# A change to a kernel

A Trainium2 kernel in Tile. Each change is traced through the code before it is run; then its result is given, and at the end why.

## The inputs

From the reference program:

~~~python
D_MODEL = 1024
BATCH = 1
SEQ = 256
DEPTH = 2
CHUNK = 64
N_MEM = 256
N_BRANCH = 5
BRANCH_WIDTH = D_MODEL // 2
N_HEADS = 4
HEAD_DIM = BRANCH_WIDTH // N_HEADS
SB_BLOCK = 128
GMLP_BLOCK = 128
GM_GROUPS = 4
CONV_WIDTH = 4
ROPE_BASE = 10000.0
EPS = 1e-6
kernel_name = "hybrid_stickbreak_mlstm_gmlp_retention_block"
_first_inputs = setup_inputs
_narrow_inputs = setup_inputs
~~~

The reference program's inputs, by name, type and shape:

~~~text
x: float32 [1, 256, 1024]
mem: float32 [1, 256, 1024]
positions: int32 [1, 256]
norm_pre: float32 [2, 1024]
norm_post: float32 [2, 1024]
w_in: float32 [2, 1024, 14344]
b_igate: float32 [2, 4]
b_fgate: float32 [2, 4]
conv_q: float32 [2, 4, 512]
conv_k: float32 [2, 4, 512]
gm_ln_g: float32 [2, 512]
gm_ln_b: float32 [2, 512]
gm_ws: float32 [2, 4, 128, 128]
gm_bs: float32 [2, 4, 128]
mem_norm: float32 [2, 1024]
w_mem_kv: float32 [2, 1024, 1024]
w_up: float32 [2, 5, 512, 1024]
w_out: float32 [2, 1024, 1024]
~~~

## The kernel

This version passes the check below. Parts that the changes do not touch are left out, as marked.

~~~python
from contextlib import ExitStack
import numpy as np
import concourse.bass as bass
import concourse.tile as tile
from concourse import mybir
from concourse._compat import with_exitstack
F32 = mybir.dt.float32
F32R = mybir.dt.float32r
I32 = mybir.dt.int32
AF = mybir.ActivationFunctionType
ALU = mybir.AluOpType
AX = mybir.AxisListType
PSUM = bass.MemoryType.PSUM
L, D, T, W, H, HD = 2, 1024, 256, 512, 4, 128
# ... lines 15 to 21 stand in the diff
            ml_q=2048, ml_k=2560, ml_v=3072, ml_o=3584, ml_z=4096, ml_if=4608,
            gm_u=4616, gm_v=5128, gm_z=5640,
            rt_q=6152, rt_k=6664, rt_v=7176, rt_z=7688,
            xa_q=8200, xa_z=8712, gates=9224)
SEQ_SECT = ["ml_v", "sb_q", "sb_k", "sb_v", "sb_z", "ml_q", "ml_k", "ml_z", "ml_o",
            "rt_q", "rt_k", "rt_v", "rt_z", "xa_q", "xa_z", "gm_u", "gm_v", "gm_z"]
BR = ["sb", "ml", "rt", "xa", "gm"]
UPN = dict(sb=0, ml=1, gm=2, rt=3, xa=4)
def chunk_list(l):
    out = [("mk", l, 0), ("mk", l, 1), ("mv", l, 0), ("mv", l, 1)]
    for s in SEQ_SECT:
        for c in range(2):
            out.append(("s", l, s, c))
    for b in BR:
        for dh in range(2):
            out += [("g", l, b, dh, 0), ("g", l, b, dh, 1), ("u", l, b, dh)]
    for kp in range(4):
        out.append(("o", l, kp))
    return out
CHUNKS = [c for l in range(L) for c in chunk_list(l)]
NPLAIN = sum(not (c[0] == "s" and c[2] == "ml_v" and c[3] == 1) for c in CHUNKS)
C_ID, C_TRIN, C_NEG, C_TRIC, C_ONE, C_INV, C_RET = 0, 128, 256, 384, 512, 640, 641
NCST = C_RET + H * 384
NVEC = 16 + 32
NROW = 3 * W + 2 * H
def constants():
    c = np.zeros((128, NCST), np.float32)
    i = np.arange(128)
    c[:, C_ID:C_ID + 128] = np.eye(128)
    c[:, C_TRIN:C_TRIN + 128] = -(i[:, None] >= i[None, :]).astype(np.float32)
    c[:, C_NEG:C_NEG + 128] = -1.0
    c[:, C_TRIC:C_TRIC + 128] = (i[:, None] <= i[None, :])
    c[:, C_ONE:C_ONE + 128] = 1.0
    half = HD // 2
    c[:, C_INV] = np.power(np.float32(10000.0), -(np.arange(half, dtype=np.float32) / np.float32(half)))[i % half]
    t = np.arange(T)
    for h in range(H):
        lg = np.log(1.0 - 2.0 ** (-5.0 - h))
        dec = np.exp(lg * np.abs(t[:, None] - t[None, :])) * ((t[:, None] // 64) <= (t[None, :] // 64)) * SCALE
        o = C_RET + h * 384
        c[:, o:o + 256] = dec[0:128, :]
        c[:, o + 256:o + 384] = dec[128:256, 128:256]
    return c
@with_exitstack
def hybrid_kernel(ctx: ExitStack, tc: tile.TileContext, x, mem, wpl, wmv, pos, vec, row, post, gmw, cst, out):
    nc = tc.nc
    act, dve, pool, pe = nc.scalar, nc.vector, nc.gpsimd, nc.tensor
    cp = ctx.enter_context(tc.tile_pool(name="cp", bufs=1))
    wp = ctx.enter_context(tc.tile_pool(name="wp", bufs=3))
    bp = ctx.enter_context(tc.tile_pool(name="bp", bufs=2))
    tp = ctx.enter_context(tc.tile_pool(name="tp", bufs=3))
    pa = ctx.enter_context(tc.tile_pool(name="pa", bufs=4, space=PSUM))
    pz = ctx.enter_context(tc.tile_pool(name="pz", bufs=4, space=PSUM))
    def fview(t):
        return t.bitcast(F32)
    def rsqrt(v, n, tag):
        y = tp.tile([128, n], F32, tag=tag + "y", name=tag + "y", bufs=2)
        pool.tensor_tensor(y, v, mhalf[:, 0:n], op=ALU.pow)
        return y
    raws, halves = {}, {}
    plain_idx = {}
    n = 0
    for ci, c in enumerate(CHUNKS):
        if c[0] == "s" and c[2] == "ml_v" and c[3] == 1:
            continue
        plain_idx[ci] = n
        n += 1
    def chunk_width(ci):
        return 2048 if ci in plain_idx else 2112
    def load(h, pieces=1):
        if h >= 2 * len(CHUNKS):
            return
        ci, s = divmod(h, 2)
        w = chunk_width(ci) // 2
        r = raws[h] = wp.tile([128, w], F32, tag="raw", name="raw", bufs=NRAW)
        src = wpl[plain_idx[ci]] if ci in plain_idx else wmv[CHUNKS[ci][1]]
# ... lines 98 to 104 stand in the diff
        w = chunk_width(hi_ // 2) // 2
        hi = wp.tile([128, w], F32R, tag="whi", name="whi", bufs=3)
        lo = wp.tile([128, w], F32R, tag="wlo", name="wlo", bufs=3)
        n = w // parts
        for p in range(parts):
            c = slice(p * n, (p + 1) * n)
# ... lines 111 to 117 stand in the diff
    xn = cp.tile([128, 2, D], F32, name="xn")
    ident = cs[:, C_ID:C_ID + 128]
    tri_r = cp.tile([128, 256], F32R, name="tri_r")
    tric = cs[:, C_TRIC:C_TRIC + 128]
    ones = cs[:, C_ONE:C_ONE + 128]
    cosT = cp.tile([128, T], F32, name="cosT")
    sinT = cp.tile([128, T], F32, name="sinT")
    rbm = cp.tile([128, T], F32, name="rbm")
    rcm = cp.tile([128, 2], F32, name="rcm")
    state = {}
    mhalf = cp.tile([128, 8], F32, name="mhalf")
    pool.memset(mhalf, -0.5)
    def vcol(l, o, n=1):
        return vecs[:, l * NVEC + o:l * NVEC + o + n]
    def bcast_col(ps, cols):
        for tb in range(2):
            pe.transpose(ps[:, tb * 128:(tb + 1) * 128], cols(tb).to_broadcast([128, 128]), ident)
    def mem_squares():
        src = state["mem"]
        sq = [bp.tile([128, 4, T], F32, tag="z", name="msq", bufs=2) for _ in range(2)]
        for i in range(2):
            act.activation(sq[i], src[:, 4 * i:4 * i + 4, :], AF.Square, scale=1.0 / 32.0)
        a, b = (t[:].rearrange("p a b -> p (a b)") for t in sq)
        dve.tensor_tensor(a, a, b, op=ALU.add)
        dve.tensor_tensor(a[:, 0:512], a[:, 0:512], a[:, 512:1024], op=ALU.add)
        dve.tensor_tensor(a[:, 0:256], a[:, 0:256], a[:, 256:512], op=ALU.add)
        state["msq"] = a
    def mem_rows():
        acc = state.pop("msq")
        ps = pz.tile([128, 512], F32, tag="sm", name="psn")
        for tb in range(2):
            pe.matmul(ps[:, tb:tb + 1], acc[:, tb * 128:(tb + 1) * 128], ones[:, 0:1], start=tb == 0, stop=tb == 1,
                      skip_group_check=True)
# ... lines 151 to 156 stand in the diff
    def row_rsqrt(src, tb):
        ss = tp.tile([128, 2], F32, tag="ss", name="ss", bufs=4)
        for i in range(2):
            sq = tp.tile([128, 512], F32, tag="t2", name="sq", bufs=5)
            act.activation(sq, src(i), AF.Square, scale=1.0 / 32.0, accum_out=ss[:, i:i + 1])
        v = tp.tile([128, 1], F32, tag="rv", name="rv", bufs=4)
        dve.scalar_tensor_tensor(v, ss[:, 0:1], EPS, ss[:, 1:2], op0=ALU.add, op1=ALU.add)
        return rsqrt(v[:], 1, f"n{tb}")
    def mm_proj(ps_ap, wh, wl, xh, xl, nk, first=True, last=True, start_bank=True):
        for k in range(nk):
            st = start_bank and first and k == 0
            pe.matmul(ps_ap, wh(k), xh(k), start=st, stop=False, skip_group_check=True)
            pe.matmul(ps_ap, wh(k), xl(k), start=False, stop=False, skip_group_check=True)
            pe.matmul(ps_ap, wl(k), xh(k), start=False, stop=last and k == nk - 1, skip_group_check=True)
    def half_proj(hi_, ps, xh, xl):
        hi, lo = halves.pop(hi_)
        s = hi_ % 2
        mm_proj(ps[:, s, :], lambda k: hi[:, k * 128:(k + 1) * 128], lambda k: lo[:, k * 128:(k + 1) * 128],
                xh, xl, KB, start_bank=s == 0)
    def half_vproj(hi_, pss, xh, xl, n):
        hi, lo = halves.pop(hi_)
        s = hi_ % 2
        for tb in range(2):
            for kk in range(4):
                k = 4 * s + kk
                a = xh(k)[:, tb * 128:(tb + 1) * 128]
                b = xl(k)[:, tb * 128:(tb + 1) * 128]
                ap, st = pss[tb]
                pe.matmul(ap, a, hi[:, kk * n:(kk + 1) * n], start=st and s == 0 and kk == 0, stop=False,
                          skip_group_check=True)
                pe.matmul(ap, a, lo[:, kk * n:(kk + 1) * n], start=False, stop=False, skip_group_check=True)
                pe.matmul(ap, b, hi[:, kk * n:(kk + 1) * n], start=False, stop=s == 1 and kk == 3,
                          skip_group_check=True)
    queue = []
    count = [0]
    done = set()
    def pop(n=1):
        for _ in range(n):
            if not queue:
                return
            u = queue[0]
            if isinstance(u, tuple):
                if u[0] not in done:
                    return
                u = u[1]
            queue.pop(0)
            u()
    def drain():
        while queue:
            k = len(queue)
            pop()
            assert len(queue) < k
    def step(mm, evac=None, units=1):
        h = count[0]
        count[0] += 1
        split(h + 2)
        mm(h)
        if evac:
            evac()
        pop(units)
    def first_halves(ps, xk):
        w = [raws.pop(0), raws.pop(1)]
        for k in range(KB):
            for s in range(2):
                o = (k % 4) * 256 + s * 128
                pe.matmul(ps[:, s, :], w[k // 4][:, o:o + 128], xk(k), start=k == 0 and s == 0,
                          stop=k == KB - 1, skip_group_check=True)
        count[0] = 2
    def whole_half(h, ps, xk):
        w = raws.pop(h)
        for k in range(KB):
            pe.matmul(ps[:, h % 2, :], w[:, k * 128:(k + 1) * 128], xk(k), start=h % 2 == 0 and k == 0,
                      stop=k == KB - 1, skip_group_check=True)
    def rope_tables(posb):
        pf = tp.tile([128, T], F32, tag="t2", name="pf", bufs=5)
        act.copy(tri_r, cs[:, C_TRIN:C_TRIN + 256])
        ang = tp.tile([128, T], F32, tag="t2", name="ang", bufs=5)
        nn = tp.tile([128, T], F32, tag="t2", name="nn", bufs=5)
        dve.tensor_copy(pf, posb)
        dve.tensor_scalar(ang, pf, cs[:, C_INV:C_INV + 1], None, op0=ALU.mult)
        two_pi = 2.0 * np.pi
        magic = 12582912.0
        dve.tensor_scalar(nn, ang, 1.0 / two_pi, magic, op0=ALU.mult, op1=ALU.add)
        dve.tensor_scalar(nn, nn, -magic, None, op0=ALU.add)
        c1 = 6.25
        c2 = 17.0 / 512.0
        c3 = two_pi - c1 - c2
        for c in (c1, c2, c3):
            dve.scalar_tensor_tensor(ang, nn, -c, ang, op0=ALU.mult, op1=ALU.add)
        lim = float(np.nextafter(np.float32(np.pi), np.float32(0)))
        dve.tensor_scalar(ang, ang, lim, -lim, op0=ALU.min, op1=ALU.max)
        act.activation(sinT, ang, AF.Sin)
        act.activation(ang, ang, AF.Abs)
        hp = tp.tile([128, 1], F32, tag="hp", name="hp", bufs=1)
        dve.memset(hp, float(np.float32(np.pi / 2)))
        act.activation(cosT, ang, AF.Sin, scale=-1.0, bias=hp)
    state = {}
    def mem_load(first=False):
        t = bp.tile([128, KB + KB * T], F32, tag="merged", name="memT", bufs=1)
        state["mem"] = t[:, KB:].rearrange("p (k t) -> p k t", k=KB)
        state["mem_g"] = t[:, 0:KB]
        if first:
            return t
        nc.sync.dma_start(state["mem"], mem[:, KB:].rearrange("p (k t) -> p k t", k=KB))
    def mem_gain():
        src, gain = state["mem"], state["mem_g"]
        g = [bp.tile([128, 4, T], F32, tag=n, name="mg", bufs=2) for n in "qk"]
        state["mh"] = [bp.tile([128, 4, T], F32R, tag="yhi", name="mh", bufs=3) for _ in range(2)]
        state["ml"] = [bp.tile([128, 4, T], F32R, tag="ylo", name="ml", bufs=3) for _ in range(2)]
        for k in range(KB):
            dve.tensor_scalar(g[k // 4][:, k % 4, :], src[:, k, :], gain[:, k:k + 1], None, op0=ALU.mult)
        for k in range(KB):
            hi, lo = state["mh"][k // 4][:, k % 4, :], state["ml"][k // 4][:, k % 4, :]
            act.activation(hi, src[:, k, :], AF.Copy, scale=gain[:, k:k + 1])
            dve.tensor_tensor(lo, g[k // 4][:, k % 4, :], fview(hi), op=ALU.subtract)
        return lambda k: g[k // 4][:, k % 4, :]
    def mem_split(l):
        src = state["mem"]
        state["mh"] = [bp.tile([128, 4, T], F32R, tag="yhi", name="mh", bufs=3) for _ in range(2)]
        state["ml"] = [bp.tile([128, 4, T], F32R, tag="ylo", name="ml", bufs=3) for _ in range(2)]
        def u(i):
            for k in (2 * i, 2 * i + 1):
                hi, lo = state["mh"][k // 4][:, k % 4, :], state["ml"][k // 4][:, k % 4, :]
                act.activation(hi, src[:, k, :], AF.Copy, scale=vcol(l, 8 + k))
                dve.scalar_tensor_tensor(lo, src[:, k, :], vcol(l, 8 + k), fview(hi), op0=ALU.mult,
                                         op1=ALU.subtract)
        return [lambda i=i: u(i) for i in range(4)]
    def x_norm_units(l):
        p = {}
        def u0(tb):
            r = row_rsqrt(lambda i: xn[:, tb, i * 512:(i + 1) * 512], tb)
            if tb == 0:
                p["x"] = bp.tile([128, 2, D], F32, tag="merged", name="xr", bufs=1)
            dve.tensor_scalar(p["x"][:, tb, :], xn[:, tb, :], r, None, op0=ALU.mult)
        def u1():
            state["hh"] = cp.tile([128, KB, T], F32R, tag="hh", name="hh")
            state["hl"] = cp.tile([128, KB, T], F32R, tag="hl", name="hl")
        def u2(i):
            ps = pz.tile([128, 2, T], F32, tag="sm", name="psh")
            for j in range(2):
                for tb in range(2):
                    k = 2 * i + j
                    pe.transpose(ps[:, j, tb * 128:(tb + 1) * 128], p["x"][:, tb, k * 128:(k + 1) * 128], ident)
            for j in range(2):
                k = 2 * i + j
                hi, lo = state["hh"][:, k, :], state["hl"][:, k, :]
# ... lines 303 to 309 stand in the diff
        mv = state["mv"] = [bp.tile([128, 2, W], F32R, tag=n, name=n, bufs=1) for n in ("mvh", "mvl")]
        mk.append(bp.tile([128, H, T], F32, tag="gate", name="mk", bufs=2))
        mv.append(bp.tile([128, 2, W], F32, tag="gate", name="mv", bufs=2))
        def evac(c, ps):
            dve.tensor_tensor(mk[2][:, 2 * c:2 * c + 2, :], ps,
                              rbm[:].unsqueeze(1).to_broadcast([128, 2, T]), op=ALU.mult)
        for c in range(2):
            if l == 0:
                ps = pa.tile([128, 2, T], F32, tag="acc", name="psk")
            else:
# ... lines 320 to 337 stand in the diff
                for f in late:
                    f()
                evac(c, ps)
        for c in range(2):
            ps = pa.tile([128, 2, T], F32, tag="acc", name="psv")
            for s in range(2):
                def evac():
                    a = mv[2][:, :, c * T:(c + 1) * T]
                    for tb in range(2):
                        act.activation(a[:, tb, :], ps[:, tb, :], AF.Copy, scale=rcm[:, tb:tb + 1])
                step(lambda h: half_vproj(h, [(ps[:, 0, :], True), (ps[:, 1, :], False)], mh, ml, T),
                     evac if s else None, units.pop(0))
    def mkv_split_units():
        def u(hi, lo, a):
            act.copy(hi, a)
            dve.tensor_tensor(lo, a, fview(hi), op=ALU.subtract)
        return [lambda m=m, s=s: u(*(a[:, s, :] for a in state[m]))
                for m, n in (("mk", 2), ("mv", 1)) for s in (slice(0, n), slice(n, 2 * n))]
    def layer(l):
        rowb = cp.tile([128, NROW], F32, tag="rowb", name="rowb", bufs=1)
        nc.sync.dma_start(rowb, row[l:l + 1, :].to_broadcast([128, NROW]))
        gw = cp.tile([128, H, 128], F32, tag="gw", name="gw", bufs=1)
        nc.sync.dma_start(gw, gmw[l])
        lng = rowb[:, 0:W]
        lnb = rowb[:, W:2 * W]
        gbs = rowb[:, 2 * W:3 * W].rearrange("p (g q) -> p g q", g=H)
        bif = rowb[:, 3 * W:3 * W + 2 * H]
        pool.memset(gw[64:128, :, 0:64], 0.0)
        hh, hl = state["hh"], state["hl"]
        xh = lambda k: hh[:, k, :]
        xl = lambda k: hl[:, k, :]
        t = {}
        psc = {}
        def proj(c, evac):
            ps = pa.tile([128, 2, T], F32, tag="acc", name="psp")
            step(lambda h: half_proj(h, ps, xh, xl))
            step(lambda h: half_proj(h, ps, xh, xl), lambda: evac(c, ps))
        def vproj(c, evac):
            ps = pa.tile([128, 2, T], F32, tag="acc", name="psp")
            f = lambda h: half_vproj(h, [(ps[:, 0, :], True), (ps[:, 1, :], False)], xh, xl, T)
            step(f)
            step(f, lambda: evac(c, ps))
        def copy_to(name, scale=None):
            t[name] = bp.tile([128, H, T], F32, tag=name[3:], name=name, bufs=2)
            def evac(c, ps):
                if scale is None:
                    act.copy(t[name][:, 2 * c:2 * c + 2, :], ps)
                else:
                    act.activation(t[name][:, 2 * c:2 * c + 2, :], ps, AF.Copy, scale=scale)
            return evac
        def vcopy_to(name):
            t[name] = bp.tile([128, 2, W], F32, tag="v", name=name, bufs=2)
            def evac(c, ps):
                act.copy(t[name][:, :, c * T:(c + 1) * T], ps)
            return evac
        def silu_to(name):
            t[name] = bp.tile([128, H, T], F32, tag="z", name=name, bufs=2)
            def evac(c, ps):
                th = tp.tile([128, 2, T], F32, tag="t2", name="th", bufs=5)
                act.activation(th, ps, AF.Tanh, scale=0.5)
                dve.scalar_tensor_tensor(t[name][:, 2 * c:2 * c + 2, :], th, 1.0, ps, op0=ALU.add, op1=ALU.mult)
            return evac
        def y_tiles(b):
            t["y1" + b] = False
            t["yh" + b] = bp.tile([128, H, T], F32R, tag="yhi", name="yh", bufs=3)
            t["yl" + b] = bp.tile([128, H, T], F32R, tag="ylo", name="yl", bufs=3)
        def y_split(b, y, hp):
            t["y1" + b] = hp == 1
            s = slice(2 * hp, 2 * hp + 2)
            act.copy(t["yh" + b][:, s, :], y)
            dve.tensor_tensor(t["yl" + b][:, s, :], y, fview(t["yh" + b][:, s, :]), op=ALU.subtract)
        def y_from(b, ps, z, hp):
            if hp == 0:
                y_tiles(b)
            y = tp.tile([128, 2, T], F32, tag="t2", name="y", bufs=5)
            dve.tensor_tensor(y, ps, z[:, 2 * hp:2 * hp + 2, :], op=ALU.mult)
            y_split(b, y, hp)
        def diag(tl):
            return tl.rearrange("p (b q) -> p b q", b=3)[:, 0:3:2, :]
        def sb_units():
# ... lines 418 to 460 left out
            def u3(g):
                po = pz.tile([128, 2, T], F32, tag="sm", name="pso")
                v, w = t["sb_v"], wt.pop(g)
# ... lines 464 to 510 left out
        def ml_gate_units():
# ... lines 512 to 543 left out
            def m4():
                ps = pz.tile([128, 512], F32, tag="sm", name="psm")
                for tb in range(2):
                    pe.transpose(ps[:, tb * 4:tb * 4 + 4], t["M"][:, tb * 128:(tb + 1) * 128], cs[0:4, C_ID:C_ID + 4])
# ... lines 548 to 556 left out
        def ml_v_section():
# ... lines 558 to 560 left out
            def evac(c, ps):
                act.copy(v[:, :, 2 * c:2 * c + 2, 0:HD],
                         ps.rearrange("p a (h d) -> p a h d", h=2))
            vproj(0, evac)
# ... lines 565 to 575 left out
        def ml_raw(name):
            t[name] = bp.tile([128, H, T + 3], F32, tag=name[3:], name=name, bufs=2)
            pool.memset(t[name][:, :, 0:3], 0.0)
            def evac(c, ps):
                act.copy(t[name][:, 2 * c:2 * c + 2, 3:T + 3], ps)
            return evac
# ... lines 582 to 609 left out
        def ml_units():
# ... lines 611 to 636 left out
            def u2(h):
                v = t["ml_v"]
                o = natural_av(P.pop(h), v[:, 0, h, :], v[:, 1, h, :], HD + 1)
# ... lines 640 to 643 left out
        def rope_to(name):
            dst = t[name] = bp.tile([128, H, T], F32, tag=name[3:], name=name, bufs=2)
            def evac(c, ps):
                mc = tp.tile([128, 2, T], F32, tag="t2", name="mc", bufs=5)
                ms = tp.tile([128, 2, T], F32, tag="t2", name="ms", bufs=5)
                dve.tensor_tensor(mc, ps, cosT[:].unsqueeze(1).to_broadcast([128, 2, T]), op=ALU.mult)
                dve.tensor_tensor(ms, ps, sinT[:].unsqueeze(1).to_broadcast([128, 2, T]), op=ALU.mult)
                for j in range(2):
                    r = slice(64 * j, 64 * j + 64)
                    dve.tensor_tensor(dst[0:64, 2 * c + j, :], mc[r, 0, :], ms[r, 1, :], op=ALU.subtract)
                    dve.tensor_tensor(dst[64:128, 2 * c + j, :], ms[r, 0, :], mc[r, 1, :], op=ALU.add)
            return evac
        def rt_units():
# ... lines 657 to 661 left out
            def u1(h):
                ps = scores(t["rt_q"], t["rt_k"], h)
                p = tp.tile([128, 384], F32, tag="pa", name="rp", bufs=3)
                dve.tensor_tensor(p, ps[:, 0:384], cs[:, C_RET + h * 384:C_RET + (h + 1) * 384], op=ALU.mult)
                P[h] = p
            def u2(h):
                v = t["rt_v"]
                s = slice(h * 128, (h + 1) * 128)
                o = natural_av(P.pop(h), v[:, 0, s], v[:, 1, s], HD)
# ... lines 671 to 673 left out
        def xa_q_to():
            q = t["xa_q"] = [bp.tile([128, H, T], F32R, tag=g, name="xa_q", bufs=2) for g in "qk"]
            def evac(c, ps):
                hi, lo = (a[:, 2 * c:2 * c + 2, :] for a in q)
                act.activation(hi, ps, AF.Copy, scale=SCALE)
                dve.scalar_tensor_tensor(lo, ps, SCALE, fview(hi), op0=ALU.mult, op1=ALU.subtract)
            return evac
        def xa_units():
            P, PT, po = {}, {}, {}
            def u1(h):
                ps = pz.tile([128, 2, T], F32, tag="sm", name="psx")
                for tb in range(2):
                    q = [a[:, h, tb * 128:(tb + 1) * 128] for a in t["xa_q"]]
                    k = [a[:, h, :] for a in state["mk"]]
# ... lines 688 to 702 left out
            def u2(h):
                p = P.pop(h)
# ... lines 705 to 713 left out
            def u3(h):
                pt = PT.pop(h)
                if h % 2 == 0:
                    po[0] = pz.tile([128, 2, T], F32, tag="sm", name="pso")
                for mb in range(2):
                    v = [a[:, mb, h * 128:(h + 1) * 128] for a in state["mv"]]
# ... lines 720 to 733 left out
        def gm_units():
# ... lines 735 to 755 left out
            def u3(hp):
                ps = pz.tile([128, 2, T], F32, tag="sm", name="psg2")
                first = True
                for j in range(2):
                    g = 2 * hp + j
                    for nb in range(2):
                        pe.matmul(ps[:, j, nb * 128:(nb + 1) * 128], t["gm_v"][:, nb, g * 128:(g + 1) * 128],
                                  gw[:, g, :], start=first, stop=(j, nb) == (1, 1), skip_group_check=True)
                        first = False
                a = tp.tile([128, 2, T], F32, tag="t2", name="gx", bufs=5)
                for j in range(2):
                    dve.tensor_tensor(a[:, j, :].rearrange("p (n q) -> p n q", n=2),
                                      ps[:, j, :].rearrange("p (n q) -> p n q", n=2),
                                      gbs[:, 2 * hp + j, :].unsqueeze(1).to_broadcast([128, 2, 128]), op=ALU.add)
# ... lines 770 to 776 left out
        def ml_o_to():
            t["ml_zo"] = t["ml_z"]
            def evac(c, ps):
                th = tp.tile([128, 2, T], F32, tag="t2", name="th", bufs=5)
                s = slice(2 * c, 2 * c + 2)
                act.activation(th, ps, AF.Tanh, scale=0.5)
                dve.tensor_scalar(th, th, 0.5, 0.5, op0=ALU.mult, op1=ALU.add)
                dve.tensor_tensor(t["ml_z"][:, s, :], t["ml_z"][:, s, :], th, op=ALU.mult)
            return evac
        def section(f, evac):
            f(0, evac)
            f(1, evac)
        def gated(units, i, flag):
            return units[:i] + [(flag, u) for u in units[i:]]
# ... lines 791 to 793 left out
        queue.extend(mkv_split_units())
        if l == 0:
            queue.append(lambda: rope_tables(state.pop("pos")))
# ... lines 797 to 799 left out
        queue.extend(ml_gate_units() + sb_units())
        section(proj, ml_raw("ml_q"))
        section(proj, ml_raw("ml_k"))
        queue.extend(conv_units("ml_q", 16) + conv_units("ml_k", 32) + ml_units())
        section(proj, silu_to("ml_z"))
        section(proj, ml_o_to())
        while len(queue) > 17:
            pop()
# ... lines 808 to 812 left out
        queue.extend(rt_units())
# ... lines 814 to 816 left out
        xu = xa_units()
        queue.extend(xu[:4])
        section(proj, gm_u_to())
        section(vproj, gm_v_to())
        section(proj, silu_to("gm_z"))
        gu = gm_units()
        queue.extend(gated(xu[4:], 0, "sb") + gated(gu, 3, "ml"))
        merged = bp.tile([128, KB, T], F32, tag="merged", name="merged", bufs=1)
        for bi, b in enumerate(BR):
            for dh in range(2):
                gt = bp.tile([128, 4, T], F32, tag="gate", name="gate", bufs=2)
                for c in range(2):
                    proj(c, lambda c, ps: act.activation(gt[:, 2 * c:2 * c + 2, :], ps, AF.Tanh, scale=0.5))
                if dh == 0 and b in ("xa", "gm"):
                    while ("yh" + b) not in t or t["y1" + b] is False:
                        pop()
                yh, yl = t["yh" + b], t["yl" + b]
                for s in range(2):
                    ps = pa.tile([128, 2, T], F32, tag="acc", name="psu")
                    def mm(h):
                        hi, lo = halves.pop(h)
                        for j in range(2):
                            mm_proj(ps[:, j, :], lambda k: hi[:, (j * 4 + k) * 128:(j * 4 + k + 1) * 128],
                                    lambda k: lo[:, (j * 4 + k) * 128:(j * 4 + k + 1) * 128],
                                    lambda k: yh[:, k, :], lambda k: yl[:, k, :], 4, start_bank=j == 0)
                    def evac():
                        m = merged[:, 4 * dh + 2 * s:4 * dh + 2 * s + 2, :]
                        g = gt[:, 2 * s:2 * s + 2, :]
                        if bi == 0:
                            dve.scalar_tensor_tensor(m, g, 1.0, ps, op0=ALU.add, op1=ALU.mult)
                        else:
                            dve.scalar_tensor_tensor(g, g, 1.0, ps, op0=ALU.add, op1=ALU.mult)
                            dve.tensor_tensor(m, m, g, op=ALU.add)
                    step(mm, evac)
            done.add(b)
        mh = cp.tile([128, KB, T], F32R, tag="hh", name="mgh")
        mlo = cp.tile([128, KB, T], F32R, tag="hl", name="mgl")
        def msplit(i):
            s = slice(2 * i, 2 * i + 2)
            act.activation(mh[:, s, :], merged[:, s, :], AF.Copy, scale=0.25)
            dve.scalar_tensor_tensor(mlo[:, s, :], merged[:, s, :], 0.25, fview(mh[:, s, :]), op0=ALU.mult,
                                     op1=ALU.subtract)
        for i in range(4):
            msplit(i)
        drain()
        gpost = cp.tile([128, D], F32, tag="rowb", name="gpost", bufs=1)
        nc.sync.dma_start(gpost, post[l:l + 1, :].to_broadcast([128, D]))
        if l + 1 < L:
            mem_load()
            queue.extend(mem_split(l + 1))
        po = [[pa.tile([128, 512], F32, tag="acc", name=f"pout{tb}{i}") for i in range(2)] for tb in range(2)]
        def mm_out(k, hi, lo, tb, i):
            a = mh[:, k, tb * 128:(tb + 1) * 128]
            b = mlo[:, k, tb * 128:(tb + 1) * 128]
            c = slice(i * 512, (i + 1) * 512)
            pe.matmul(po[tb][i], a, hi[:, c], start=k == 0, stop=False)
            pe.matmul(po[tb][i], a, lo[:, c], start=False, stop=False)
            pe.matmul(po[tb][i], b, hi[:, c], start=False, stop=k == KB - 1)
        nl = 3 if l == L - 1 else 2
        for k in range(KB - nl):
            def mm(h):
                hi, lo = halves.pop(h)
                for tb in range(2):
                    for i in range(2):
                        mm_out(k, hi, lo, tb, i)
            step(mm)
        def mm_last(h):
# ... lines 884 to 892 stand in the diff
        drain()
        pn = {}
        def p0(tb):
            pn["r", tb] = row_rsqrt(lambda i: po[tb][i], tb)
        def p1(tb):
            for i in range(2):
                og = tp.tile([128, 512], F32, tag="t2", name="og", bufs=5)
                xs = xn[:, tb, i * 512:(i + 1) * 512]
                dve.scalar_tensor_tensor(og, po[tb][i], pn["r", tb], gpost[:, i * 512:(i + 1) * 512], op0=ALU.mult,
                                         op1=ALU.mult)
                dve.tensor_tensor(xs, xs, og, op=ALU.add)
        def tail():
            c = [slice(i * 512, (i + 1) * 512) for i in range(2)]
            og = [[tp.tile([128, 512], F32, tag="t2", name="og", bufs=5) for _ in range(2)] for _ in range(2)]
            ss = tp.tile([128, 4], F32, tag="ss4", name="ss4", bufs=1)
            v = tp.tile([128, 4], F32, tag="rv4", name="rv4", bufs=1)
            xs = lambda tb, i: xn[:, tb, c[i]]
            r = [None, None]
            def last(tb, i, queue):
                dve.scalar_tensor_tensor(xs(tb, i), og[tb][i], r[tb], xs(tb, i), op0=ALU.mult, op1=ALU.add)
                queue.dma_start(out[:, tb, c[i]], xs(tb, i))
            def square(tb, i):
                j = 2 * tb + i
                sq = tp.tile([128, 512], F32, tag="t2", name="sq", bufs=5)
                act.activation(sq, po[tb][i], AF.Square, scale=1.0 / 32.0, accum_out=ss[:, j:j + 1])
            def gain(tb, i):
                dve.tensor_tensor(og[tb][i], po[tb][i], gpost[:, c[i]], op=ALU.mult)
            def root(tb):
                dve.scalar_tensor_tensor(v[:, tb:tb + 1], ss[:, 2 * tb:2 * tb + 1], EPS, ss[:, 2 * tb + 1:2 * tb + 2],
                                         op0=ALU.add, op1=ALU.add)
                r[tb] = rsqrt(v[:, tb:tb + 1], 1, f"n{tb}")
            for i in range(2):
                square(0, i)
                gain(0, i)
            root(0)
            square(1, 0)
            last(0, 0, nc.sync)
            last(0, 1, nc.sync)
            gain(1, 0)
            square(1, 1)
            root(1)
            gain(1, 1)
            last(1, 0, nc.scalar)
            last(1, 1, nc.sync)
        if l == L - 1:
            E = mybir.EngineType
            with tc.manual_schedule(engines={E.SP, E.Activation, E.DVE, E.Pool}):
                tail()
        else:
            queue.extend([lambda f=f, tb=tb: f(tb) for tb in range(2) for f in (p0, p1)])
    with tc.manual_schedule(engines={mybir.EngineType.SP}):
        warm = tp.tile([128, 1], F32, tag="hp", name="warm", bufs=1)
        pool.memset(warm, 0.0)
        wm = tp.tile([128, 384], F32, tag="pa", name="wm", bufs=3)
        pool.memset(wm, 0.0)
# ... lines 948 to 954 stand in the diff
            nc.scalar.dma_start(m[:, a:b], mem[:, a:b])
        act.activation(warm, warm, AF.Exp)
        for h in range(4):
# ... lines 958 to 974 stand in the diff
            if l + 1 < L:
                queue.extend(x_norm_units(l + 1))
                mkv(l + 1, [3, 3, 2, 1, 2, 2, 0, 0])
                drain()
        drain()
TCARGS = dict(schedule_with_timeline_sim=True)
_INS = ["x", "mem", "wpl", "wmv", "pos", "vec", "row", "post", "gmw", "cst"]
def layout(inp):
    f = np.float32
    a = {k: np.asarray(v) for k, v in inp.items()}
    def tr(z):
        return np.ascontiguousarray(z[0].T.reshape(KB, 128, T).transpose(1, 0, 2))
    def nat(z):
        return np.ascontiguousarray(z[0].reshape(2, 128, D).transpose(1, 0, 2))
    def proj(w, cols):
        return w[:, cols].reshape(KB, 128, 2, 128).transpose(1, 2, 0, 3).reshape(128, 2048)
    def vproj(w, cols):
        return w[:, cols].reshape(KB, 128, len(cols)).transpose(1, 0, 2).reshape(128, KB * len(cols))
    wpl = np.empty((NPLAIN, 128, 2048), f)
    wmv = np.empty((L, 128, 2112), f)
    n = 0
    for c in CHUNKS:
        kind, l = c[0], c[1]
        w_in = a["w_in"][l]
        if kind == "mk" and c[1:] == (0, 0):
            v = vproj(a["w_mem_kv"][l], np.arange(256))
        elif kind == "mk":
            v = proj(a["w_mem_kv"][l], np.arange(256) + 256 * c[2])
        elif kind == "mv":
            v = vproj(a["w_mem_kv"][l], np.arange(256) + W + 256 * c[2])
        elif kind == "s":
            cols = SECT[c[2]] + 256 * c[3] + np.arange(256)
            if c[2] == "ml_v" and c[3] == 1:
                wmv[l] = vproj(w_in, np.concatenate([cols, SECT["ml_if"] + np.arange(8)]))
                continue
            if c[2].endswith("_v"):
                v = vproj(w_in, cols)
            else:
                if c[2] in ("rt_q", "rt_k"):
                    cols = cols.reshape(2, 2, 64).transpose(1, 0, 2).reshape(256)
                v = proj(w_in, cols)
        elif kind == "g":
            v = proj(w_in, SECT["gates"] + UPN[c[2]] * D + 512 * c[3] + 256 * c[4] + np.arange(256))
        elif kind == "u":
            w = a["w_up"][l, UPN[c[2]]][:, 512 * c[3]:512 * c[3] + 512]
            v = w.reshape(4, 128, 4, 128).transpose(1, 2, 0, 3).reshape(128, 2048)
        else:
            w = a["w_out"][l][256 * c[2]:256 * c[2] + 256]
            v = w.reshape(2, 128, D).transpose(1, 0, 2).reshape(128, 2048)
        wpl[n] = v
        n += 1
    vec = np.empty((128, L, NVEC), f)
    row = np.empty((L, NROW), f)
    for l in range(L):
        for o, name in ((0, "norm_pre"), (8, "mem_norm")):
            vec[:, l, o:o + 8] = a[name][l].reshape(KB, 128).T
        for o, name in ((16, "conv_q"), (32, "conv_k")):
            vec[:, l, o:o + 16] = a[name][l].reshape(4, H, 128).transpose(2, 1, 0).reshape(128, 16)
        row[l] = np.concatenate([a["gm_ln_g"][l], a["gm_ln_b"][l], a["gm_bs"][l].reshape(-1),
                                 a["b_igate"][l], a["b_fgate"][l]])
    mem = np.empty((128, KB + KB * T), f)
    mem[:, :KB] = a["mem_norm"][0].reshape(KB, 128).T
    mem[:, KB:] = tr(a["mem"]).reshape(128, KB * T)
    return dict(x=nat(a["x"]), mem=mem, wpl=wpl, wmv=wmv, pos=np.ascontiguousarray(a["positions"]),
                vec=np.ascontiguousarray(vec.reshape(128, L * NVEC)), row=row,
                post=np.ascontiguousarray(a["norm_post"]),
                gmw=np.ascontiguousarray(a["gm_ws"].transpose(0, 3, 1, 2)), cst=constants())
# ... lines 1042 to 1048 stand in the diff
        arr = lay[name]
        arrays[f"in_{name}_dram"] = arr
        args.append(nc.dram_tensor(f"in_{name}_dram", arr.shape, mybir.dt.from_np(arr.dtype),
                                   kind="ExternalInput").ap())
    args.append(nc.dram_tensor("out_0_dram", (128, 2, D), F32, kind="ExternalOutput").ap())
    with tile.TileContext(nc, schedule_with_timeline_sim=True) as tc:
        hybrid_kernel(tc, *args)
    r = run(nc, [arrays], core_ids=[0])
    o = np.asarray(r.results[0]["out_0_dram"])
    return np.ascontiguousarray(o.transpose(1, 0, 2)).reshape(1, T, D)
~~~

## The check

Each version is built for the chip and then run in the instruction-level simulator with its race detector on. The run must end, and the outputs must be finite and agree with the reference within bounds. A version can fail by a data race, a semaphore race, a deadlock, NaN or inf, wrong values, a read of memory that it has not written, or a refusal by the build. The simulator fills memory that was never written with NaN and refuses most reads of bytes that still belong to an earlier tile. Tile gives a tile its slot at its first write; tiles of one tag take their slots in the order in which the code first writes them, while other ready work may be reordered; a deadlock over slots is found when the kernel is built. The race detector takes semaphore waits and drains, with what follows from them, as order. Queue order serves between TensorE's matmuls and transposes, except in the row-tile case below; on another engine it does not order a compute instruction's write after an earlier compute instruction's read, whatever the distance. It also counts as data races, when nothing orders them, two engines on one PSUM bank and 32-partition quadrant, reads included; two matmuls from different row tiles of one tiling mode into one bank and quadrant; and two Pool instructions in which different Q7 cores both read or both write the same 16 partitions, the cores being counted from each operand's start partition. A wait on an engine's compute instruction covers its earlier compute instructions. Most reads of SBUF or PSUM bytes last written under another tensor's name are refused, padding included.

## Change 1, to the kernel above

~~~diff
--- before.py
+++ after.py
@@ -15,7 +15,7 @@
 KB = D // 128
 NBR = 5
 EPS = 1e-6
-NRAW = 4
+NRAW = 7
 NSH = 1
 SCALE = HD ** -0.5
 SECT = dict(sb_q=0, sb_k=512, sb_v=1024, sb_z=1536,
@@ -98,7 +98,7 @@
         n = w // pieces
         return [lambda p=p: nc.sync.dma_start(r[:, p * n:(p + 1) * n], src[:, s * w + p * n:s * w + (p + 1) * n])
                 for p in range(pieces)]
-    def split(hi_, parts=1, reload=True):
+    def split(hi_, parts=1):
         if hi_ >= 2 * len(CHUNKS):
             return
         r = raws.pop(hi_)
@@ -111,7 +111,7 @@
             act.copy(hi[:, c], r[:, c])
             dve.tensor_tensor(lo[:, c], r[:, c], fview(hi[:, c]), op=ALU.subtract)
         halves[hi_] = (hi, lo)
-        for f in (load(hi_ + NRAW) if reload else None) or ():
+        for f in load(hi_ + NRAW) or ():
             f()
     cs = cp.tile([128, NCST], F32, name="cs")
     vecs = cp.tile([128, L * NVEC], F32, name="vecs")
@@ -151,6 +151,7 @@
         v = tp.tile([128, 2], F32, tag="nv", name="nv", bufs=2)
         dve.tensor_scalar(v, ps[:, 0:2], EPS, None, op0=ALU.add)
         pool.tensor_tensor(rcm, v, mhalf[:, 0:2], op=ALU.pow)
+    def mem_cols():
         pb = pz.tile([128, 512], F32, tag="sm", name="psb")
         bcast_col(pb, lambda tb: rcm[:, tb:tb + 1])
         act.copy(rbm, pb[:, 0:T])
@@ -303,7 +304,7 @@
                 act.activation(hi, ps[:, j, :], AF.Copy, scale=vcol(l, k))
                 dve.scalar_tensor_tensor(lo, ps[:, j, :], vcol(l, k), fview(hi), op0=ALU.mult, op1=ALU.subtract)
         return [lambda: u0(0), lambda: u0(1), u1] + [lambda i=i: u2(i) for i in range(4)]
-    def mkv(l, units, others=None):
+    def mkv(l, units):
         mh = lambda k: state["mh"][k // 4][:, k % 4, :]
         ml = lambda k: state["ml"][k // 4][:, k % 4, :]
         mk = state["mk"] = [bp.tile([128, H, T], F32R, tag=n, name=n, bufs=1) for n in ("mkh", "mkl")]
@@ -320,18 +321,17 @@
                 ps = pz.tile([128, 2, T], F32, tag="sm", name="psk")
             if l == 0 and c == 0:
                 first_halves(ps, state["mg"])
-                for f in others():
-                    f()
-                split(3, reload=False)
+                for h in (0, 1):
+                    for f in load(h + NRAW):
+                        f()
+                split(3)
                 late = [lambda ps=ps: evac(0, ps)]
                 continue
             for s in range(2):
                 if l == 0 and s == 0:
                     step(lambda h: whole_half(h, ps, state["mg"]), mem_squares, units.pop(0))
-                    for f in load(6) + load(7):
+                    for f in load(2 + NRAW):
                         f()
-                    nc.sync.dma_start(state["pos"], pos.to_broadcast([128, T]))
-                    nc.sync.dma_start(cs[:, C_RET:NCST], cst[:, C_RET:NCST])
                     continue
                 step(lambda h: half_proj(h, ps, mh, ml), (lambda: evac(c, ps)) if s and l else None, units.pop(0))
             if l == 0:
@@ -884,9 +884,10 @@
             w = [halves.pop(h - nl + 1 + j) for j in range(nl)]
             with tc.manual_schedule(engines={mybir.EngineType.PE}):
                 for tb in range(2):
-                    for i in range(2):
-                        for j in range(nl):
-                            mm_out(KB - nl + j, *w[j], tb, i)
+                    for js in (range(nl - 1), range(nl - 1, nl)) if tb == 0 else (range(nl),):
+                        for i in range(2):
+                            for j in js:
+                                mm_out(KB - nl + j, *w[j], tb, i)
         for _ in range(nl - 1):
             step(lambda h: None)
         step(mm_last)
@@ -948,7 +949,7 @@
         pw = pz.tile([128, 512], F32, tag="sm", name="pw")
         for _ in range(5):
             pe.matmul(pw[:, 0:256], wm[:, 0:128], wm[:, 128:384], start=True, stop=True)
-        first = [load(0, 2), load(1, 2), load(2), load(3)]
+        first = [load(0, 2), load(1, 2)] + [load(h) for h in range(2, NRAW)]
         m = mem_load(True)
         cut = [0] + [KB + 2 * i * T for i in range(1, 5)]
         for a, b in zip(cut, cut[1:]):
@@ -958,17 +959,22 @@
             for f in first[h]:
                 f()
         nc.sync.dma_start(vecs, vec)
+        first[4][0]()
+        nc.sync.dma_start(cs[:, 0:C_RET], cst[:, 0:C_RET])
+        nc.sync.dma_start(xn[:, 0, :], x[:, 0, :])
+        first[5][0]()
+        nc.sync.dma_start(xn[:, 1, :], x[:, 1, :])
+        first[6][0]()
         state["mg"] = mem_gain()
         queue.append(mem_rows)
-        queue.extend(x_norm_units(0))
+        xu = x_norm_units(0)
+        queue.extend(xu[:2] + [mem_cols] + xu[2:])
         posb = state["pos"] = tp.tile([128, T], I32, tag="sa", name="posb", bufs=2)
-        def others():
-            yield from load(4)
-            yield lambda: nc.sync.dma_start(cs[:, 0:C_RET], cst[:, 0:C_RET])
-            yield lambda: nc.sync.dma_start(xn[:, 0, :], x[:, 0, :])
-            yield from load(5)
-            yield lambda: nc.sync.dma_start(xn[:, 1, :], x[:, 1, :])
-        mkv(0, [1, 1, 2, 1, 2, 1], others)
+        def late():
+            nc.sync.dma_start(posb, pos.to_broadcast([128, T]))
+            nc.sync.dma_start(cs[:, C_RET:NCST], cst[:, C_RET:NCST])
+        queue.insert(5, late)
+        mkv(0, [1, 1, 2, 1, 2, 1])
         drain()
         for l in range(L):
             layer(l)
@@ -1042,7 +1048,7 @@
 def kernel(**inputs):
     import concourse.bacc as bacc
     from concourse.bass_utils import run_bass_kernel_spmd as run
-    nc = bacc.Bacc("TRN2", target_bir_lowering=False, num_devices=1)
+    nc = bacc.Bacc("TRN2", target_bir_lowering=False, num_devices=1, dynamic_dma_scratch_size=2048)
     lay = layout(inputs)
     arrays, args = {}, []
     for name in _INS:
~~~

### Trace

1. Hunks in order.
 - `NRAW` 4 to 7: tag "raw" in `wp` grows to seven slots of up to 1056 fp32.
 - `split` loses `reload` and always calls `load(hi_ + NRAW)`.
 - `mem_rows` is cut after the `rcm` write; a new `mem_cols` holds `bcast_col` and `act.copy(rbm, ...)`.
 - `mkv` loses `others`.
 - In the l == 0 path, `load(7)` and `load(8)` follow `first_halves`, `split(3)` now reloads, and `load(9)` replaces `load(6) + load(7)`. The `pos` and `C_RET` DMAs leave.
 - `mm_last` gets another loop order over `j` and `i` for tb 0.
 - `first` holds seven loads, with first[4] to first[6] issued among the `cs` and `xn` DMAs. The queue gets `mem_cols` and `late`.
 - `dynamic_dma_scratch_size=2048` is given to Bacc.

2. Space. The widest raw tile is 1056 * 4 = 4224 B, so three more slots add 12672 B per partition. If the scratch falls from the 16 KiB carveout that the Trainium skill's SBUF page describes to 2048 B, 14336 B come free. Growth is below that, and the total cannot be formed from the printed lines. Every printed DMA goes through `nc.sync` or `nc.scalar`, and the skill's DMA page ties the descriptor rings to the GpSimd path, so no printed DMA needs the smaller scratch.

3. Does every half get loaded exactly once before its pop? The start gives 0 to 6: the loop `for h in range(4)` issues 0 to 3, and the new lines issue 4, 5 and 6. `first[4][0]()` takes a single piece, and `load(h)` has `pieces=1`, so the list has one entry. After `first_halves`, 7 and 8 load. `split(3)` loads 10. In the step with h = 2, `split(4)` loads 11, `whole_half` pops raw 2, and then `load(2 + NRAW)` gives 9. The step with h = 3 runs `split(5)` and loads 12; h = 4 runs `split(6)` and loads 13; h = 7 runs `split(9)`, whose raw exists. At the end, `load` returns None past the last half and `or ()` absorbs it. The set is complete.

4. Can the first-write order 7, 8, 10, 11, 9 lock the slots? Raws 0 and 1 are released by `first_halves`, which needs neither 7 nor 8. Raw 3 is released by `split(3)`, raw 4 by `split(4)`, raw 2 by `whole_half(2)`. When 9 is written, the live raws are 5, 6, 7, 8, 10 and 11, six of seven. None of the releasing instructions needs a later load. `whi` and `wlo` have three buffers, and only halves 3 and 4 are held there. No cycle appears.

5. The `mm_last` order. For tb 0, with nl = 2, the accesses go j = 0 for i = 0 and 1, then j = 1 for i = 0 and 1; with nl = 3, j = 0 and 1 for each i, then j = 2. For tb 1, `js` is the whole range. Each pair (tb, i) still receives each j once, in rising k, and `po[tb][i]` are four separate [128, 512] fp32 tiles, one bank each. `start` is only at k == 0 and `stop` at k == 7, which is still the last write to that bank. The sums keep their order.

6. The `late` queue entry. The queue before the insert is mem_rows, u0(0), u0(1), mem_cols, u1, u2(0) to u2(3). `queue.insert(5, late)` puts it after u1. It writes `posb` and `cs[:, C_RET:NCST]`. `rope_tables` is queued only in `layer(0)`, after the `drain()` that follows `mkv`, and `C_RET` columns are read in `rt_units`, later still. Both reads come after their writes, in code order. The name `late` inside `mkv` is a local list and does not meet this one.

7. The moved write. Before the change, `mem_rows` ended with `act.copy(rbm, pb[:, 0:T])`; that line now sits in `mem_cols`. Who reads `rbm`? `evac` in `mkv` does: `dve.tensor_tensor(mk[2][...], ps, rbm[:].unsqueeze(1).to_broadcast([128, 2, T]), op=ALU.mult)`. Is `mem_cols` popped before that line is reached for l == 0?

8. Trips by hand with units [1, 1, 2, 1, 2, 1].
 - c = 0: `first_halves`, the loads, `split(3)`, `late = [...]`, `continue`. No `step` runs, so nothing is popped.
 - c = 1, s = 0: `step(..., mem_squares, units.pop(0))` with 1. `mem_squares` sets `state["msq"]` and then one unit goes: `mem_rows`, which writes `rcm` only.
 - c = 1, s = 1: `step(half_proj, None, 1)`. `s and l` is 0, so there is no evac in the step, and one unit goes: u0(0).
 - Then `if l == 0:` runs `for f in late: f()` and `evac(c, ps)`.
 At this point the queue is u0(1), mem_cols, u1, late, u2(0) and on. `mem_cols` has not been emitted.

9. Is there another writer of `rbm` earlier? It is declared as `rbm = cp.tile([128, T], F32, name="rbm")`, a single tile in `cp`. The printed writers reduce to the copy in `mem_cols`; no memset touches it, and the omitted parts lie in `layer`, which runs after `mkv(0, ...)`. The hunk supplies original lines 320 to 337 in full, up to `if l == 0:`, so no hidden pop lies between the last step and the evacs.

10. Might Tile's reordering put the copy ahead of the multiply? Dependencies are tracked from the traced order of accesses: the two multiplies are traced first, so the later copy to `rbm` becomes a write after a read and is held behind them. `mem_cols` is traced only in the next pops: psv c = 0, s = 0 takes two units, u0(1) and mem_cols. That is after both evacs on every schedule.

11. The consequence. Both layer-0 `mk[2]` halves are formed with a tile that has no first write yet, hence no slot with data of its own. Such a read meets bytes never written, or bytes of nothing valid. If it were let through, NaN would spread into `mk` and the `mkv_split_units` output. `rcm`, by contrast, is written by `mem_rows` before the psv evacs read it, so only `rbm` is affected.

12. Weighing. The loads, slots, PSUM order and late DMAs all close on the printed lines; space closes only if the scratch parameter frees what it seems to. The read of `rbm` ahead of its only write is certain on every schedule, since it follows from the unit counts. The forecast is an unwritten read at the layer-0 `evac`; a refusal naming the unallocated tile at build, or NaN, is the lesser alternative form of the same fault.

Verdict before the run: it reads memory that it has not written, or goes out of bounds (chance of passing: 3 in 100).

### Result

The version read memory that it had not written, or went out of bounds.

~~~text
RuntimeError: Attempt to read data for sbuf tensor rbm_79 (id: 12) accessed memory that's uninitialized
~~~

## Trying a fix

Steps 7 to 9 found this fault. The message names `rbm_79`, the tile whose only writer is the copy in `mem_cols`. The second entry of `[1, 1, 2, 1, 2, 1]` must be 3, so that `mem_cols` is traced before the layer-0 `evac`; the split and queue order stay.

~~~diff
--- before.py
+++ after.py
@@ -975,5 +975,5 @@
             nc.sync.dma_start(cs[:, C_RET:NCST], cst[:, C_RET:NCST])
         queue.insert(5, late)
-        mkv(0, [1, 1, 2, 1, 2, 1])
+        mkv(0, [1, 3, 2, 1, 2, 1])
         drain()
         for l in range(L):
~~~

The second layer-0 step now pops u0(0), u0(1) and `mem_cols`, so `rbm` is written before both multiplies. The units sum to 10, the length of the queue, and `late` still precedes `rope_tables`. u0(1) moves ahead of the evacs, but its `xn` DMA is already issued; psn and psb fit the four "sm" slots. The remaining risk is a second fault among the loads or the smaller scratch, which the first stop may have hidden. Chance of passing: 88 in 100.

The patched version passed the check.

The run confirms that with three units in the second layer-0 step `rbm` is written before its readers, and that no second fault hid behind the stop; the patched version was not run on a chip. The patch cures the fault and gives up the late place of `mem_cols` and u0(1), now ahead of both evacs. "must be 3" is too strong: by the code, first entries 2 and 2, or `mem_cols` queued directly after `mem_rows`, also trace the write of `rbm` before both evacs; neither was run.

## Why change 1 failed

The deciding rule is that a write must be traced before its reader: tracing order fixes the dependency, so a copy traced later is held behind the reads. It comes from the code and the message. Before change 1 `mem_rows` held the copy and was the first unit popped, ahead of both evacs.

A chip would multiply layer 0's memory keys by leftover SBUF bytes: harm by the code, not run.

The trace in hindsight. The trace reached the real cause. Step 8 decided it by counting pops, step 9 excluded another writer and step 10 excluded reordering; all three hold. Recounted: raw loads 7, 8, 10, 11, 9; six live raws before 9; 12672 B of growth against 14336 B; `late` after u1. The result settles the doubt in step 12: the build accepted the kernel, and the simulator stopped at the read rather than reporting NaN. Step 2 rested on a guess about what the scratch parameter frees; the build's acceptance shows that the version fits. The patched version keeps the loads, the scratch size, the queue order and the `mm_last` order unchanged.

To carry over. When part of a queued unit is split off into a later unit, find each reader of what it writes and confirm that the new unit is traced first: by its place in the queue for a queued reader, by counting the pops for a direct one.
